# A change to a kernel

A Trainium2 kernel in raw Bass. Each change is traced through the code before it is run; then its result is given, and at the end why.

## The inputs

From the reference program:

~~~python
D_MODEL = 1024
BATCH = 1
SEQ = 128
DEPTH = 1
DEC_BATCH = 1
DEC_SEQ = 256
PAST_LEN = 128
GRID_W = 64
D_MIX = D_MODEL
D_RNN = D_MIX // 2
D_FOURIER = D_MIX - D_RNN
RNN_HEADS = 8
RNN_HEAD_DIM = D_RNN // RNN_HEADS
CONV_W = 4
CONV_LEFT = 2
RG_C = 8.0
FOURIER_GROUPS = 4
FOURIER_GROUP_DIM = D_FOURIER // FOURIER_GROUPS
D_IN = 2 * D_RNN + D_FOURIER
N_GROUPS = 4
EXPERTS_PER_GROUP = 4
N_EXPERTS = N_GROUPS * EXPERTS_PER_GROUP
TOP_K = 2
D_EXPERT = D_MODEL // 2
ALPHA = (2.0 * DEPTH) ** 0.25
BETA = (8.0 * DEPTH) ** -0.25
LN_EPS = 1e-5
N_MOD = 6
kernel_name = "hybrid_rglru_fnet_hmoe_flow_step"
~~~

The reference program's inputs, by name, type and shape:

~~~text
x_prompt: float32 [1, 128, 1024]
x_sample: float32 [1, 256, 1024]
state_rglru: float32 [1, 1, 2, 512]
c: float32 [1, 1024]
c_ctx: float32 [1024]
ln_in_g: float32 [1024]
ln_in_b: float32 [1024]
w_ada: float32 [1, 1024, 6144]
b_ada: float32 [1, 6144]
w_in: float32 [1, 1024, 1536]
conv_w: float32 [1, 4, 512]
conv_b: float32 [1, 512]
rg_wa: float32 [1, 2, 8, 64, 64]
rg_ba: float32 [1, 2, 512]
rg_wi: float32 [1, 2, 8, 64, 64]
rg_bi: float32 [1, 2, 512]
rg_lam: float32 [1, 2, 512]
fn_w: float32 [1, 4, 128, 128]
fn_b: float32 [1, 512]
w_out: float32 [1, 1024, 1024]
ln1_g: float32 [1, 1024]
ln1_b: float32 [1, 1024]
router_g_w: float32 [1, 1024, 4]
router_g_b: float32 [1, 4]
router_e_w: float32 [1, 1024, 16]
router_e_b: float32 [1, 16]
ex_w_gate: float32 [1, 16, 1024, 512]
ex_w_up: float32 [1, 16, 1024, 512]
ex_w_down: float32 [1, 16, 512, 1024]
ln2_g: float32 [1, 1024]
ln2_b: float32 [1, 1024]
~~~

## The kernel

This version passes the check below. Parts that the changes do not touch are left out, as marked.

~~~python
from contextlib import ExitStack
import numpy as np
import concourse.bass as bass
from concourse import mybir
F32 = mybir.dt.float32
F32R = mybir.dt.float32r
BF16 = mybir.dt.bfloat16
U32 = mybir.dt.uint32
I32 = mybir.dt.int32
ALU = mybir.AluOpType
ACT = mybir.ActivationFunctionType
AX = mybir.AxisListType
P = 128
D = 1024
KD = D // P
SEQ = 128
LAT = 256
TOK = SEQ + LAT
NT = TOK // P
DR = D // 2
CR = DR // P
FG = 4
NE = 16
# ... lines 24 to 30 left out
W = SEQ + 3 + LAT + 1
TC = [0, SEQ + 3, SEQ + 3 + P]
# ... lines 33 to 35 left out
UNIT = 4096
RING = 6
NP1 = 17
HALF = P // 2
CAP = P
PASSES = TOK // CAP
YROWS = NE * CAP
FAR = 1e5
C_ID, C_TRI, C_ONE, C_IOTA = 0, 128, 256, 384
# ... lines 45 to 49 left out
F_CH, F_CTX, F_LAT = 0, 256, 512
NDFT = 512 + 2 * 512
A_C, A_CTX, A_BADA, A_LNG, A_LNB, A_CW, A_CB, A_L1G, A_L1B, NA = 0, 8, 16, 64, 72, 80, 96, 100, 108, 116
B_BA, B_BI, B_LAM, B_ST, B_FB, NB = 0, 8, 16, 24, 32, 36
# ... lines 54 to 84 left out
def build(nc, t):
    ctx = ExitStack()
    with ctx:
        def sem(name):
            return ctx.enter_context(nc.semaphore(name))
        def at(name, off, shape, dt=F32):
            return nc.alloc_sbuf_tensor_at(name, shape, dt, offset=off)
        base = (nc._sbuf_addr_for_side("left") + 31) // 32 * 32
        RB = UNIT * 4
        ring = [at(f"ring{s}", base + s * RB, [P, UNIT]) for s in range(RING)]
        wlo = [at(f"wlo{s}", base + s * RB, [P, UNIT], F32R) for s in range(RING)]
        o = base + RING * RB
        xn = at("xn", o, [P, NT, D])
# ... lines 98 to 113 left out
        stat = keep("stat", [P, NT, 16])
# ... lines 115 to 117 left out
        posn = keep("posn", [P, PASSES, 2, NT], U32)
        wk = keep("wk", [P, 2, NT])
# ... lines 120 to 133 left out
        h2b = at("h2b", A0, [P, 3, NT, D], BF16)
# ... lines 135 to 145 left out
        ysb = at("ysb", o, [P, D]); o += D * 4
        tt = at("tt", M0, [P, 2, D])
        h2T = at("h2T", M0 + 2 * D * 4, [P, KD, TOK])
        B0 = max(o, M0 + 2 * D * 4 + KD * TOK * 4)
        whi = [at(f"whi{j}", B0 + j * RB, [P, UNIT], F32R) for j in range(3)]
        end = B0 + 3 * RB
        assert end <= base + nc.sbuf_bytes_remaining
        hT = at("hT", B0, [P, KD, W])
        mixT = at("mixT", B0, [P, CR, TOK])
# ... lines 155 to 160 stand in the diff
        Z = at("Z", o, [P, 2, NT, 2 * P]); o += 2 * NT * 2 * P * 4
        dft = at("dft", o, [P, NDFT]); o += NDFT * 4
        fnw = at("fnw", o, [P, FG, P]); o += FG * P * 4
        hfb = at("hfb", o, [P, 2, W]); o += 2 * W * 4
        assert o <= end
        rows = at("rows", B0 + RB, [P, 8, D])
        o = A0
        gtmp = at("gtmp", o, [P, 3, 4, W])
        pos = at("pos", o, [P, 2, D])
# ... lines 170 to 177 left out
        rowB = at("rowB", B0 + 2 * RB + P * 4, [P, P])
        y12 = at("y12", base, [P, 2, NT, D])
        fin = at("fin", base + 2 * NT * D * 4, [P, NT, D])
        ln2 = at("ln2", base + 3 * NT * D * 4, [P, 2, D])
        PS = ctx.enter_context(nc.psum_tensor("PS", [P, 8, 512], F32))
        Y_dram = [nc.dram_tensor(f"y_rows{pb}", (YROWS, D), F32, kind="Internal").ap() for pb in range(PASSES)]
        s = {n: sem(n) for n in (
            "const_in rowA_in rowB_in x_in pos_in lnin_in wbd_in smallw_in ln1_in ln2_in rtr_in "
            "cols_ps cols_sb cond_done zeroed ln_xhat xT_ps xT_sb mrow_sb modT_ps mod_sb cm_done h_done "
# ... lines 187 to 195 stand in the diff
        def need(eng, name, value):
            if isinstance(value, int) and value <= 0:
                return
            eng.wait_ge(s[name], value)
        def p1_loaded(eng, u):
            slot = (u + 1) % RING
            eng.wait_ge(ring_in[slot], 16 * ((u + 1) // RING + (slot > 0)))
# ... lines 203 to 207 left out
        p1_units = ([(ada, SH1 * D), (ada, SH1 * D + 512), (ada, SC1 * D), (ada, SC1 * D + 512)]
                    + [(win, 0), (win, 1024), (win, 512)]
# ... lines 210 to 215 stand in the diff
        ada_order = [SH1, SC1, G1, SH2, SC2, G2]
        experts = [
# ... lines 218 to 221 left out
        def passes(eng, body, after_counts):
            body(0)
            after_counts()
            most = eng.value_load(cnt[0:1, 0:1], min_val=0, max_val=TOK)
# ... lines 226 to 238 left out
        def pairs(eng, prologue, body, pb):
            ge0 = pb * NE
            prologue(ge0)
            for p in range(2):
                body(ge0 + p, p, pb * (NE // 2), p, False)
            with eng.Fori(1, NE // 2 - 1) as it:
                for p in range(2):
                    body(ge0 + it * 2 + p, it * 2 + p, pb * (NE // 2) + it, p, False)
            for p in range(2):
                body(ge0 + NE - 2 + p, NE - 2 + p, pb * (NE // 2) + NE // 2 - 1, p, p == 1)
        @block.sync
        def _(sp):
# ... lines 251 to 272 left out
            with sp.Fori(1, NE // 2) as it:
                for p in range(2):
                    load(it * 2 + p, it * 2 + p, p, False)
            sp.wait_ge(s["route_done"], 1)
            most = sp.value_load(cnt[0:1, 0:1], min_val=0, max_val=TOK)
            with sp.Fori(1, PASSES) as pb:
                with sp.If(most > pb * CAP):
                    with sp.Fori(0, NE // 2) as it:
                        for p in range(2):
                            load(pb * NE + it * 2 + p, it * 2 + p, p, False)
            sp.wait_ge(s["passes_done"], 1)
# ... lines 284 to 290 stand in the diff
        @block.scalar
        def _(act):
            n_step = [0]
            def root(n):
                i = n % NT
                act.wait_ge(s["var_done"], n + 1)
                act.activation(stat[:, i, 13:14], stat[:, i, 13:14], ACT.Sqrt).then_inc(s["root_done"], 1)
            def link(ins):
                n_step[0] += 1
                ins.then_inc(s["act_step"], 1)
                act.wait_ge(s["act_step"], n_step[0])
# ... lines 302 to 339 left out
            def gate(it):
                c, d = it // 2, it % 2
                q = it % 4
                act.wait_ge(s["gate_ps"], it + 1)
                if it >= 4:
                    act.wait_ge(s["scan_done"], it - 3)
                if it >= 2:
                    act.wait_ge(s["rec_v"], it - 1)
                tr, a_, q_, v_ = rtmp[:, it % 2], gtmp[:, 0, q], gtmp[:, 1, q], gtmp[:, 2, q]
                if it == 0:
                    act.wait_ge(s["xn_done"], NT)
                link(act.activation(tr, PS[:, 4, 0:W], ACT.Tanh, bias=bga[:, 4 * d + c:4 * d + c + 1], scale=0.5))
                act.activation(q_, PS[:, 5, 0:W], ACT.Tanh, bias=bga[:, 8 + 4 * d + c:9 + 4 * d + c], scale=0.5)\
                    .then_inc(s["gate_act"], 1)
                sc = spl[:, 5, 4 * d + c:4 * d + c + 1]
                act.activation(v_, tr, ACT.Tanh, bias=sc, scale=sc).then_inc(s["ta_done"], 1)
                act.activation(a_, tr, ACT.Exp, bias=sc, scale=sc).then_inc(s["ta_done"], 1)
                act.wait_ge(s["ta_done"], 2 * it + 2)
                act.activation(tr, a_, ACT.Square).then_inc(s["sq_done"], 1)
                if q == 3:
                    act.wait_ge(s["rec_v"], it + 1)
                    act.activation(gtmp[:, 2], gtmp[:, 2], ACT.Sqrt, scale=-1.0).then_inc(s["mult_done"], 1)
            for w in range(12):
                if w % 4 == 3:
                    act.wait_ge(s["p1_used"], 5 + w // 4)
# ... lines 365 to 367 left out
                src = PS[:, w % 4, 0:W]
                if w < 4:
# ... lines 370 to 379 stand in the diff
                    act.copy(Z[:, c % 2, 0:2, :], PS[:, 6, :].rearrange("p (i n) -> p i n", n=256))
                    act.copy(Z[:, c % 2, 2, :], PS[:, 7, 0:256]).then_inc(s["z_sb"], 1)
                    act.wait_ge(s["gelu_t"], c + 1)
                    act.activation(xpad[:, c, 0:W], xpad[:, c, 0:W], ACT.Tanh, scale=float(np.sqrt(2 / np.pi)))\
# ... lines 384 to 386 left out
            act.wait_ge(s["yr_done"], CR)
            for r in range(6):
                act.wait_ge(s["row_ps"], r + 1)
                act.copy(rows[:, r, :], PS[:, 6:8, :].rearrange("p a n -> p (a n)")).then_inc(s["row_sb"], 1)
                if r == 0:
                    for k, n in enumerate(("ln1_g", "ln1_b")):
# ... lines 393 to 416 stand in the diff
                    if h == 0:
                        act.wait_ge(ring_in[3 * p + j], q * 16 + 16 * ((NP1 + 1) // RING + (3 * p + j > 0)))
                        need(act, "unit_used", ge * 3 + (j - 2))
                    a, b = halves[h]
                    act.copy(whi[j][:, a:b], ring[3 * p + j][:, a:b]).then_inc(s["hi_done"], 1)
            def x_hi(ge, n):
                def copy(dst, src):
                    act.wait_ge(s["x_disp"], ge + 1)
                    need(act, "unit_used", ge * 3 - 1)
                    act.copy(dst, src).then_inc(s["xs_hi"], 1)
                fork(act, n,
                     lambda: copy(xsH[:, :, 0:HALF], PS[:, 0, :].rearrange("p (k n) -> p k n", n=HALF)),
# ... lines 429 to 434 stand in the diff
                    act.activation(rt[:, 6, :, 0:NG], rt[:, 5, :, 0:NG], ACT.Exp).then_inc(s["pos_pool"], 1)
                    act.activation(rs[:, 5, :], rs[:, 4, :], ACT.Exp).then_inc(s["pos_pool"], 1)
                    act.wait_ge(s["h2_done"], NT)
                split_hi(ge, q, 0, 1)
                if isinstance(ge, int):
# ... lines 440 to 442 left out
                if isinstance(ge, int):
# ... lines 444 to 447 left out
            def body(ge, e, q, p, last, pb):
# ... lines 449 to 459 left out
                def hidden_few():
                    act.wait_ge(s["ht_ps"], ge + 1)
                    need(act, "unit_used", ge * 3)
                    act.activation(sgT[:, :, :], PS[:, 4, 0:KF * HALF].rearrange("p (k n) -> p k n", n=HALF), ACT.Tanh,
                                   scale=0.5).then_inc(s["ht_act"], 1)
# ... lines 465 to 468 left out
                def rows_few():
                    act.wait_ge(s["unit_used"], ge * 3 + 3)
                    need(act, "y_stored", ge * 16)
                    act.copy(ylow[:, :], PS[HALF:CAP, 5:7, :].rearrange("p a n -> p (a n)"))
                    act.copy(ysb[0:HALF, :], PS[0:HALF, 5:7, :].rearrange("p a n -> p (a n)")).then_inc(s["y_sb"], 1)
                def rows_many():
                    act.wait_ge(s["unit_used"], ge * 3 + 3)
                    need(act, "y_stored", ge * 16)
                    act.copy(ysb[:, :], PS[:, 5:7, :].rearrange("p a n -> p (a n)")).then_inc(s["y_sb"], 1)
                fork(act, n, gate_few, gate_many)
                if not last:
                    split_hi(ge + 1, q1, 1 - p, 0)
                fork(act, n, hidden_few, hidden_many)
                if not last:
                    split_hi(ge + 1, q1, 1 - p, 1, (0,))
                    x_hi(ge + 1, n1)
                    split_hi(ge + 1, q1, 1 - p, 1, (1,))
# ... lines 486 to 493 stand in the diff
            n_norm = [0]
            def step(ins):
                n_step[0] += 1
                ins.then_inc(s["dve_step"], 1)
# ... lines 498 to 516 stand in the diff
            dve.tensor_copy(cols[:, :], PS[:, 0, 0:NA + NB]).then_inc(s["cols_sb"], 1)
            dve.wait_ge(s["cols_sb"], 1)
# ... lines 519 to 558 left out
            for k in range(KD):
                for q, (c0, n) in enumerate(SEG):
                    last = dve.tensor_scalar(hT[:, k, c0:c0 + n], hT[:, k, c0:c0 + n], cmod[:, 0, k, q:q + 1],
# ... lines 562 to 577 left out
            for b in range(2):
# ... lines 579 to 588 left out
                for it in range(4 * b, 4 * b + 4):
                    c, d = it // 2, it % 2
                    for n, (c0, m) in enumerate(SEG):
                        st = cols[:, NA + B_ST + 4 * d + c:NA + B_ST + 4 * d + c + 1] if n else 0.0
# ... lines 593 to 602 left out
                    dve.tensor_copy(stin[:, 4 * d + c:4 * d + c + 1], hfb[:, d, edge:edge + 1]).then_inc(s["state_done"], 1)
# ... lines 604 to 616 left out
            dve.wait_ge(s["p1_used"], 7)
            for c in range(CR):
# ... lines 619 to 623 left out
                dve.nop().then_inc(s["yr_done"], 1)
# ... lines 625 to 630 left out
            b1col = cols[:, A_L1B:A_L1B + KD].unsqueeze(2).broadcast_to([P, KD, 2])
            link(dve.tensor_scalar(sc2, sc2, 1.0, None, ALU.add))
# ... lines 633 to 670 stand in the diff
                                   rb[:, :].unsqueeze(1).broadcast_to([P, NT, 20]), ALU.add))
            gl, el = lg[:, :, 0:NG], lg[:, :, NG:]
# ... lines 673 to 681 left out
            dve.wait_ge(s["st_ps"], 1)
            dve.tensor_copy(strow[0:8, :], PS[0:8, 2, 128:256]).then_inc(s["st_row"], 1)
# ... lines 684 to 730 left out
            def split_lo(ge, p, j, hs=(0, 1)):
                for h in hs:
                    a, b = h * UNIT // 2, (h + 1) * UNIT // 2
                    dve.wait_ge(s["hi_done"], ge * 6 + (2 * j + h + 1))
                    dve.tensor_tensor(wlo[3 * p + j][:, a:b], ring[3 * p + j][:, a:b], whi[j][:, a:b].bitcast(F32),
                                      ALU.subtract).then_inc(s["lo_done"], 1)
# ... lines 737 to 740 left out
                    dve.tensor_tensor(dst, src, high.bitcast(F32), ALU.subtract).then_inc(s["xs_ready"], 1)
# ... lines 742 to 746 left out
            def choose(ge, e, pb):
# ... lines 748 to 751 left out
                dve.tensor_tensor(sel[:, :, :], i0.unsqueeze(1).broadcast_to([P, NT, CAP]),
                                   ra.unsqueeze(2).broadcast_to([P, NT, CAP]), ALU.is_equal).then_inc(s["sel_ready"], 1)
            def prologue(ge, pb):
                if isinstance(ge, int):
                    dve.wait_ge(s["route_done"], 1)
                choose(ge, 0, pb)
                if isinstance(ge, int):
                    positions()
                n = tokens_of(dve, 0, pb)
# ... lines 761 to 767 stand in the diff
                def up_few():
                    dve.wait_ge(s["unit_used"], ge * 3 + 2)
                    need(dve, "ht_ps", ge)
                    dve.tensor_copy(hid[:, :], PS[:, 3, :]).then_inc(s["u_done"], 1)
                def up_many():
                    dve.wait_ge(s["unit_used"], ge * 3 + 2)
                    dve.wait_ge(s["g_done"], ge + 1)
                    need(dve, "ht_ps", ge)
                    dve.scalar_tensor_tensor(out=hid[:, :], in0=sg[:, :], scalar=1.0, in1=PS[:, 2, :], op0=ALU.add,
                                             op1=ALU.mult).then_inc(s["silu_done"], 1)
                    dve.wait_ge(s["silu_done"], ge + 1)
                    dve.scalar_tensor_tensor(out=hid[:, :], in0=hid[:, :], scalar=0.5, in1=PS[:, 3, :], op0=ALU.mult,
                                             op1=ALU.mult).then_inc(s["u_done"], 1)
                def hidden_few():
                    dve.wait_ge(s["ht_act"], ge + 1)
# ... lines 783 to 790 left out
                    dve.tensor_copy(hTH[:, :, 0:HALF], hidT[:, :, :]).then_inc(s["hth_done"], 1)
                    dve.wait_ge(s["hth_done"], ge + 1)
                    dve.tensor_tensor(hTH[:, :, HALF:CAP], hidT[:, :, :], hTH[:, :, 0:HALF].bitcast(F32), ALU.subtract)\
                        .then_inc(s["hts_ready"], 1)
                def hidden_many():
                    dve.nop().then_inc(s["hid_done"], 1)
                    dve.nop().then_inc(s["hth_done"], 1)
                    dve.wait_ge(s["ht_act"], ge + 1)
                    dve.tensor_tensor(hTL[:, :, :], PS[:, 4, :].rearrange("p (k n) -> p k n", n=CAP),
                                      hTH[:, :, :].bitcast(F32), ALU.subtract).then_inc(s["hts_ready"], 1)
                if not last:
                    choose(ge + 1, e + 1, pb)
                fork(dve, n, up_few, up_many)
                if not last:
                    split_lo(ge + 1, 1 - p, 0, (0,))
                fork(dve, n, hidden_few, hidden_many)
                if not last:
# ... lines 808 to 830 stand in the diff
            def link(ins):
                n_step[0] += 1
                ins.then_inc(s["pool_step"], 1)
                pool.wait_ge(s["pool_step"], n_step[0])
# ... lines 835 to 841 left out
            pool.memset(hT[:, :, W - 1:W], 0.0).then_inc(s["zeroed"], 1)
# ... lines 843 to 871 left out
            pool.wait_ge(s["y_zeroed"], 16)
# ... lines 873 to 876 left out
            pool.wait_ge(s["ln1_in"], 32)
            for i in range(NT):
                pool.wait_ge(s["h2_done"], i + 1)
                link(pool.tensor_tensor(xn[:, i, :], xn[:, i, :], rows[:, 6, :], ALU.mult))
                pool.tensor_tensor(xn[:, i, :], xn[:, i, :], rows[:, 7, :], ALU.add).then_inc(s["x1_done"], 1)
            pool.wait_ge(s["st_row"], 1)
# ... lines 883 to 891 stand in the diff
                        pool.wait_ge(s["y_sum"], ge + 1)
                        pool.dma_start(Y_dram[pb][bass.ds(e * CAP, HALF)], ysb[0:HALF, :]).then_inc(s["y_stored"], 16)
                    def many():
                        pool.nop().then_inc(s["y_sum"], 1)
# ... lines 896 to 902 stand in the diff
            for pb in range(1, PASSES):
# ... lines 904 to 923 stand in the diff
            ones = cst[:, C_ONE:C_ONE + P]
# ... lines 925 to 929 left out
            def ada_sums(n, u):
                p1_loaded(pe, u)
                w = unit3(ring[(u + 1) % RING])
# ... lines 933 to 936 left out
                for k in range(KD):
                    j = k % 4
                    mm = pe.matmul(PS[32 * j:32 * j + 32, ABANK[n], :], cond32[:, k, :], w[:, k, :],
                                   start=(k < 4), stop=(k >= 4))
                mm.then_inc(s["p1_used"], 1)
            def ada_cols(n):
# ... lines 943 to 946 left out
                for q in range(4):
                    mm = pe.matmul(PS[:, 7, 2 * (c0 + q):2 * (c0 + q) + 2], mrow[:, q * P:(q + 1) * P],
                                   cst[:, C_SUM:C_SUM + 2], start=True, stop=True)
                mm.then_inc(s["modT_ps"], 1)
            for i in range(NT):
# ... lines 952 to 954 left out
                for k in range(KD):
                    mm = pe.transpose(PS[:, 2 * i + k // 4, (k % 4) * P:(k % 4 + 1) * P], xn[:, i, k * P:(k + 1) * P], ident)
# ... lines 957 to 964 left out
            def project(w):
# ... lines 966 to 972 left out
                for k in range(KD):
                    if w == 0:
                        pe.wait_ge(s["h_done"], k + 1)
                    mm = pe.matmul(PS[:, w % 4, 0:W], wt[:, k, (w % 4) * P:(w % 4 + 1) * P], hT[:, k, :],
                                   start=(k == 0), stop=(k == KD - 1))
                mm.then_inc(s["p1_used" if w % 4 == 3 else "win_ps"], 1)
            def chan_dft(g):
# ... lines 980 to 986 left out
                for i in range(NT):
                    out = PS[:, 6, i * 256:(i + 1) * 256] if i < 2 else PS[:, 7, 0:256]
                    mm = pe.matmul(out, xf[:, g, TC[i]:TC[i] + P], dft[:, F_CH:F_CH + 256], start=True, stop=True)
                mm.then_inc(s["z_ps"], 1)
            def pos_dft(g):
# ... lines 992 to 999 left out
                for m in range(2):
                    for h in range(2):
                        mm = pe.matmul(PS[:, 4, SEQ:TOK], z[:, 1 + m, h * P:(h + 1) * P],
# ... lines 1003 to 1005 left out
            def fourier_out(g):
                pe.wait_ge(s["f_sb"], g + 1)
                need(pe, "yf_sb", g)
                pe.matmul(PS[:, 5, 0:TOK], fnw[:, g, :], FTs[:, g % 2, :], start=True, stop=True).then_inc(s["yf_ps"], 1)
            def gate(it):
                c, d = it // 2, it % 2
                pe.wait_ge(s["conv_done"], c + 1)
                if it == 0:
                    pe.wait_ge(s["wbd_in"], 64)
                    pe.wait_ge(s["mrow_sb"], 4)
                else:
                    pe.wait_ge(s["gate_act"], it)
                for gi in range(2):
                    mm = pe.matmul(PS[:, 4 + gi, 0:W], wbd[:, 8 * gi + 4 * d + c, :], xc[:, c, :],
                                   start=True, stop=True)
# ... lines 1021 to 1029 stand in the diff
                    chan_dft(w - 8)
                if w > 8:
                    fourier_out(w - 9)
            pos_dft(FG - 1)
            pe.wait_ge(s["z_sb"], FG)
            ada_sums(4, 7)
            fourier_out(FG - 1)
            pe.wait_ge(s["f_sb"], FG)
# ... lines 1038 to 1041 left out
            def row(r, j, q):
                if r > 0:
                    pe.wait_ge(s["row_sb"], r)
                else:
                    pe.wait_ge(s["mod_sb"], 10)
                if r == 2:
                    pe.wait_ge(s["mod2_done"], 1)
                for k in range(KD):
                    mm = pe.matmul(PS[:, 6 + k // 4, (k % 4) * P:(k % 4 + 1) * P],
# ... lines 1051 to 1077 stand in the diff
                for k in range(KD):
                    mm = pe.matmul(PS[:, 0, 20 * i:20 * i + 20], h2T[:, k, i * P:(i + 1) * P], wr[:, k, :],
                                   start=(k == 0), stop=(k == KD - 1))
                return mm
            pe.wait_ge(s["row_sb"], 6)
# ... lines 1083 to 1085 left out
            ada_sums(11, 16)
            ada_cols(11)
# ... lines 1088 to 1095 stand in the diff
            pe.wait_ge(s["assign_done"], 1)
            for i in range(NT + 1):
                for j in range(min(i, NT - 1) + 1):
                    mm = pe.matmul(PS[:, 1, NE * i:NE * (i + 1)], cst[:, C_TRI:C_TRI + P] if j == i else ones,
                                   rt[:, 3, j, :], start=(j == 0), stop=(j == min(i, NT - 1)))
            mm.then_inc(s["rank_ps"], 1)
            def dispatch(ge, n):
                pe.wait_ge(s["sel_ready"], ge + 1)
                need(pe, "xs_ready", ge)
                def tokens(slots):
                    per = 512 // slots
                    for k in range(KD):
                        out = PS[:, k // per, (k % per) * slots:(k % per + 1) * slots]
                        for m in range(3 * NT):
                            part, i = m // NT, m % NT
                            mm = pe.matmul(out, h2b[:, 2 - part, i, k * P:(k + 1) * P],
# ... lines 1112 to 1114 left out
            def prologue(ge, pb):
                if isinstance(ge, int):
                    pe.wait_ge(s["h2b3"], NT)
                    pe.wait_ge(s["route_done"], 1)
                dispatch(ge, tokens_of(pe, 0, pb))
            def body(ge, e, q, p, last, pb):
                n = tokens_of(pe, e, pb)
                n1 = None if last else tokens_of(pe, e + 1, pb)
                def products(out, xh, xl, wh, wl, kk, width):
                    n_h = width // 512
                    trio = [(xh, wh), (xh, wl)] + ([(xl, wh)] if xl is not None else [])
                    for k in range(kk):
                        for m, (x, w) in enumerate(trio):
                            for h in range(n_h):
                                mm = pe.matmul(out[h], x[:, k, :], w[:, k, h * 512:(h + 1) * 512],
                                               start=(k == 0 and m == 0), stop=(k == kk - 1 and m == len(trio) - 1))
# ... lines 1131 to 1137 stand in the diff
                            need(pe, "u_done", ge)
                        products([PS[:, 2 + j, :]], xsH, xsL if many else None, unit3(whi[j]), unit3(wlo[3 * p + j]), KD, 512)
                def turn(many):
                    pe.wait_ge(s["g_done"], ge + 1)
                    pe.wait_ge(s["u_done"], ge + 1)
                    need(pe, "hts_ready", ge)
                    if many:
                        for k in range(KF):
                            mm = pe.transpose(PS[:, 4, k * P:(k + 1) * P], hid[:, k * P:(k + 1) * P], ident)
                    else:
                        for x, bank in ((sg, 4), (hid, 7)):
                            for k in range(KF):
                                mm = pe.matmul(PS[:, bank, k * HALF:(k + 1) * HALF], x[:, k * P:(k + 1) * P],
                                               cst[:, C_TWO:C_TWO + HALF], start=True, stop=True)
# ... lines 1152 to 1158 stand in the diff
                def whole(many):
                    first(many)
                    turn(many)
                fork(pe, n, lambda: whole(False), lambda: whole(True))
                if not last:
# ... lines 1164 to 1170 stand in the diff
                                   modT[:, G2 * KD + k, q:q + 1].broadcast_to([P, P]), ident, start=True, stop=True)
            mm.then_inc(s["g2_ps"], 1)
# ... lines 1173 to 1200 left out
~~~

## The check

Each version is built for the chip and then run in the instruction-level simulator with its race detector on. The run must end, and the outputs must be finite and agree with the reference within bounds. A version can fail by a data race, a semaphore race, a deadlock, NaN or inf, wrong values, a read of memory that it has not written, or a refusal by the build. The simulator fills memory that was never written with NaN and refuses most reads of bytes that still belong to an earlier tile.

## Change 1, to the kernel above

~~~diff
--- before.py
+++ after.py
@@ -155,6 +155,9 @@
         FTs = at("FTs", B0 + KD * W * 4, [P, 2, TOK])
         rtmp = at("rtmp", B0 + KD * W * 4, [P, 2, W])
         assert KD * W * 4 + 2 * W * 4 <= RB
+        tt3 = at("tt3", B0 + 8192, [P, D])
+        assert CR * TOK * 4 <= 8192 and 8192 + D * 4 <= KD * W * 4
+        tts = [tt[:, 0, :], tt[:, 1, :], tt3[:, :]]
         o = B0 + RB
         gr = at("gr", o, [P, CR, W]); o += CR * W * 4
         xf = at("xf", o, [P, FG, W]); o += FG * W * 4
@@ -187,9 +190,10 @@
             "win_ps win_sb conv_done gate_ps gate_act rec_v mult_done q_done ta_done sq_done scan_done gelu_t gelu_th gelu_done yr_done "
             "z_ps z_sb f_ps f_sb yf_ps yf_sb row_ps row_sb mix_ps xn_done xn_pool mixsum x1n x1_done h2_done "
             "h2b1 mod2_done h2r h2b2 h2b3 h2T_ps h2T_sb lg_ps assign_done rank_ps route_done pos_pool "
-            "p1_used unit_used hi_done lo_done sel_ready x_disp xs_hi xs_ready g_done u_done silu_done hid_done hth_done ht_act "
-            "ht_ps hts_ready y_sb y_sum y_stored y_zeroed passes_done gathered gathered0 gathered1 gathered2 g2_ps fin_act fin_done out_done var_done root_done state_done st_ps st_row st_out "
+            "p1_used unit_used hi_done lo_done lo_pool sel_ready x_disp xs_hi xs_ready g_done u_done silu_done hid_done hth_done ht_act "
+            "ht_ps hts_ready y_sb y_sum y_stored y_zeroed passes_done gathered g2_ps fin_y1 fin_stat fin_norm fin_mul fin_done fin_last banks_free out_done var_done root_done state_done st_ps st_row st_out "
             "dve_step act_step pool_step").split()}
+        gathered_in = [[sem(f"gathered_in{pb}_{i}") for i in range(NT)] for pb in range(PASSES)]
         ring_in = [sem(f"ring_in{k}") for k in range(RING)]
         def unit3(buf, n=512):
             return buf[:, :].rearrange("p (k n) -> p k n", n=n)
@@ -210,6 +214,7 @@
                     + [(ada, G1 * D), (ada, G1 * D + 512), (ada, SH2 * D), (ada, SH2 * D + 512),
                        (ada, SC2 * D), (ada, SC2 * D + 512)]
                     + [(wout, 0), (wout, 512)] + [(ada, G2 * D), (ada, G2 * D + 512)])
+        GATES_AFTER = {4: (0, 1), 5: (2, 3), 7: (4, 5), 8: (6, 7)}
         ADA_GROUPS = [4, 6, 10, 12]
         ADA_UNIT = [0, 1, 2, 3, 7, 8, 9, 10, 11, 12, 15, 16]
         ABANK = [6, 4] * 5 + [6, 6]
@@ -284,7 +289,10 @@
             for r, n in enumerate(("ln2_g", "ln2_b")):
                 sp.dma_start(ln2[:, r, :], t[n].partition_broadcast(P)).then_inc(s["ln2_in"], 16)
             for i in range(NT):
-                sp.wait_ge(s["fin_done"], i + 1)
+                if i < NT - 1:
+                    sp.wait_ge(s["fin_done"], i + 1)
+                else:
+                    sp.wait_ge(s["fin_last"], 1)
                 dst = t["y_prompt"][0] if i == 0 else t["y_sample"][0, (i - 1) * P:i * P]
                 sp.dma_start(dst, fin[:, i, :]).then_inc(s["out_done"], 16)
             sp.wait_ge(s["out_done"], 16 * NT)
@@ -370,10 +378,11 @@
                     act.copy(xpad[:, c, 2:2 + W], src).then_inc(s["win_sb"], 1)
                 elif w < 8:
                     act.copy(xf[:, c, :], src).then_inc(s["win_sb"], 1)
-                    gate(2 * c)
-                    gate(2 * c + 1)
                 else:
                     act.copy(gr[:, c, :], src).then_inc(s["win_sb"], 1)
+                for it in GATES_AFTER.get(w, ()):
+                    gate(it)
+                if w >= 8:
                     act.wait_ge(s["z_ps"], c + 1)
                     if c >= 2:
                         act.wait_ge(s["f_ps"], c - 1)
@@ -393,24 +402,23 @@
                         act.dma_start(rows[:, 6 + k, :], t[n].partition_broadcast(P)).then_inc(s["ln1_in"], 16)
             def h2_copies(i):
                 act.wait_ge(s["h2_done"], i + 1)
-                act.copy(h2b[:, 0, i, :], tt[:, i % 2, :]).then_inc(s["h2b1"], 1)
+                act.copy(h2b[:, 0, i, :], tts[i]).then_inc(s["h2b1"], 1)
                 act.wait_ge(s["h2T_ps"], i + 1)
                 act.copy(h2T[:, :, i * P:(i + 1) * P], PS[:, 2 * i:2 * i + 2, :].rearrange("p a (k n) -> p (a k) n", n=P))\
                     .then_inc(s["h2T_sb"], 1)
             def h2_second(i):
                 act.wait_ge(s["h2r"], i + 1)
-                act.copy(h2b[:, 1, i, :], tt[:, i % 2, :]).then_inc(s["h2b2"], 1)
+                act.copy(h2b[:, 1, i, :], tts[i]).then_inc(s["h2b2"], 1)
             root(NT)
+            root(NT + 1)
             ada_rows(10)
             h2_copies(0)
-            root(NT + 1)
             ada_rows(11)
             h2_copies(1)
-            h2_second(0)
             root(NT + 2)
             h2_copies(2)
-            h2_second(1)
-            h2_second(2)
+            for i in range(NT):
+                h2_second(i)
             halves = [(0, UNIT // 2), (UNIT // 2, UNIT)]
             def split_hi(ge, q, p, j, hs=(0, 1)):
                 for h in hs:
@@ -429,6 +437,8 @@
                      lambda: copy(xsH[:, :, :], PS[:, 0:2, :].rearrange("p a (k n) -> p (a k) n", n=CAP)))
             def prologue(ge, pb):
                 q = ge // 2
+                if isinstance(ge, int):
+                    act.wait_ge(s["h2b3"], NT)
                 split_hi(ge, q, 0, 0)
                 if isinstance(ge, int):
                     act.wait_ge(s["assign_done"], 1)
@@ -486,8 +496,21 @@
                     split_hi(ge + 1, q1, 1 - p, 2)
                 fork(act, n, rows_few, rows_many)
             passes(act, lambda pb: pairs(act, lambda ge: prologue(ge, pb), lambda *a: body(*a, pb), pb), lambda: None)
-            for i in range(NT):
+            def share(i):
+                act.wait_ge(gathered_in[0][i], 32)
+                act.wait_ge(s["gathered"], i + 1)
+                act.activation(fin[:, i, :], y12[:, 0, i, :], ACT.Copy, scale=wk[:, 0, i:i + 1]).then_inc(s["fin_y1"], 1)
+            def normal(i):
                 root(2 * NT + i)
+                act.wait_ge(s["fin_stat"], i + 1)
+                act.activation(fin[:, i, :], fin[:, i, :], ACT.Identity, scale=stat[:, i, 13:14],
+                               bias=stat[:, i, 14:15]).then_inc(s["fin_norm"], 1)
+            share(0)
+            share(1)
+            normal(0)
+            share(2)
+            normal(1)
+            normal(2)
         @block.vector
         def _(dve):
             n_step = [0]
@@ -498,19 +521,23 @@
             def link(ins):
                 step(ins)
                 dve.wait_ge(s["dve_step"], n_step[0])
-            def norm_stats(x, i, st):
+            def norm_var(x, st):
                 step(dve.bn_stats(st[:, 0:6], x[:, 0:512]))
                 link(dve.bn_stats(st[:, 6:12], x[:, 512:1024]))
                 link(dve.bn_aggr(st[:, 12:14], st[:, 0:12].rearrange("p (a b) -> p a b", b=6)))
                 dve.tensor_scalar(st[:, 13:14], st[:, 13:14], LN_EPS, None, ALU.add).then_inc(s["var_done"], 1)
+            def norm_root(st):
                 n_norm[0] += 1
                 dve.wait_ge(s["root_done"], n_norm[0])
                 link(dve.reciprocal(st[:, 13:14], st[:, 13:14]))
+            def norm_stats(x, st):
+                norm_var(x, st)
+                norm_root(st)
             for i in range(NT):
                 dve.wait_ge(s["x_in"], 16 * NT)
                 if i > 0:
                     dve.wait_ge(s["xn_pool"], i)
-                norm_stats(xn[:, i, :], i, stat[:, i, :])
+                norm_stats(xn[:, i, :], stat[:, i, :])
                 dve.tensor_scalar(xn[:, i, :], xn[:, i, :], stat[:, i, 12:13], stat[:, i, 13:14],
                                   ALU.subtract, ALU.mult).then_inc(s["ln_xhat"], 1)
             dve.wait_ge(s["cols_ps"], 1)
@@ -633,38 +660,37 @@
             link(dve.tensor_tensor(cmod[:, 1], sc2, b1col, ALU.mult))
             link(dve.tensor_tensor(sh2, sh2, cmod[:, 1], ALU.add))
             dve.tensor_tensor(sc2, sc2, g1col, ALU.mult).then_inc(s["mod2_done"], 1)
-            dve.wait_ge(s["row_sb"], 6)
+            dve.wait_ge(s["row_sb"], 2)
             dve.wait_ge(s["xn_done"], NT)
-            dve.wait_ge(s["ln1_in"], 32)
-            def low_parts(i):
-                dve.wait_ge(s["h2b1"], i + 1)
-                dve.wait_ge(s["h2T_ps"], i + 1)
-                dve.wait_ge(s["h2_done"], i + 1)
-                dve.tensor_tensor(tt[:, i % 2, :], tt[:, i % 2, :], h2b[:, 0, i, :], ALU.subtract).then_inc(s["h2r"], 1)
-                dve.wait_ge(s["h2b2"], i + 1)
-                dve.wait_ge(s["h2r"], i + 1)
-                dve.tensor_tensor(h2b[:, 2, i, :], tt[:, i % 2, :], h2b[:, 1, i, :], ALU.subtract).then_inc(s["h2b3"], 1)
+            def low_parts():
+                for i in range(NT):
+                    dve.wait_ge(s["h2b1"], i + 1)
+                    dve.wait_ge(s["h2T_ps"], i + 1)
+                    dve.wait_ge(s["h2_done"], i + 1)
+                    dve.tensor_tensor(tts[i], tts[i], h2b[:, 0, i, :], ALU.subtract).then_inc(s["h2r"], 1)
+                for i in range(NT):
+                    dve.wait_ge(s["h2b2"], i + 1)
+                    dve.wait_ge(s["h2r"], i + 1)
+                    dve.tensor_tensor(h2b[:, 2, i, :], tts[i], h2b[:, 1, i, :], ALU.subtract).then_inc(s["h2b3"], 1)
             for i in range(NT):
                 if i < NT - 1:
                     dve.wait_ge(s["mix_ps"], i + 1)
                 else:
                     dve.wait_ge(s["p1_used"], 15)
-                x, m = xn[:, i, :], tt[:, i % 2, :]
-                if i >= 2:
-                    low_parts(i - 2)
-                    dve.wait_ge(s["h2b3"], i - 1)
+                x, m = xn[:, i, :], tts[i]
                 link(dve.tensor_tensor(m, PS[:, 2 * i:2 * i + 2, :].rearrange("p a n -> p (a n)"),
                                        rows[:, 1 if i else 0, :], ALU.mult))
                 link(dve.scalar_tensor_tensor(out=x, in0=x, scalar=ALPHA, in1=m, op0=ALU.mult, op1=ALU.add))
-                norm_stats(x, i, stat[:, i, :])
+                norm_stats(x, stat[:, i, :])
                 link(dve.tensor_scalar(x, x, stat[:, i, 12:13], stat[:, i, 13:14], ALU.subtract, ALU.mult))
                 q = 1 if i else 0
+                if i == 0:
+                    dve.wait_ge(s["row_sb"], 6)
                 link(dve.tensor_tensor(m, x, rows[:, 2 + q, :], ALU.mult))
                 dve.tensor_tensor(m, m, rows[:, 4 + q, :], ALU.add).then_inc(s["h2_done"], 1)
             for n in range(10, 12):
                 mod_out(n)
-            low_parts(1)
-            low_parts(2)
+            low_parts()
             dve.wait_ge(s["lg_ps"], 1)
             dve.wait_ge(s["rtr_in"], 64)
             link(dve.tensor_tensor(lg[:, :, :], PS[:, 0, 0:NT * 20].rearrange("p (i n) -> p i n", n=20),
@@ -761,7 +787,7 @@
                 split_lo(ge, 0, 0)
                 x_lo(ge, n)
                 split_lo(ge, 0, 1)
-                split_lo(ge, 0, 2)
+                split_lo(ge, 0, 2, (0,))
             def body(ge, e, q, p, last, pb):
                 n = tokens_of(dve, e, pb)
                 n1 = None if last else tokens_of(dve, e + 1, pb)
@@ -808,23 +834,40 @@
                     split_lo(ge + 1, 1 - p, 0, (1,))
                     x_lo(ge + 1, n1)
                     split_lo(ge + 1, 1 - p, 1)
-                    split_lo(ge + 1, 1 - p, 2)
+                    split_lo(ge + 1, 1 - p, 2, (0,))
             passes(dve, lambda pb: pairs(dve, lambda ge: prologue(ge, pb), lambda *a: body(*a, pb), pb), lambda: None)
-            dve.wait_ge(s["g2_ps"], 1)
-            dve.wait_ge(s["ln2_in"], 32)
-            for i in range(NT):
-                dve.wait_ge(s["gathered"], 1)
+            dve.nop().then_inc(s["banks_free"], 1)
+            def residual(i):
+                dve.wait_ge(s["fin_y1"], i + 1)
                 m = fin[:, i, :]
-                link(dve.tensor_scalar(m, y12[:, 0, i, :], wk[:, 0, i:i + 1], None, ALU.mult))
                 link(dve.scalar_tensor_tensor(out=m, in0=y12[:, 1, i, :], scalar=wk[:, 1, i:i + 1], in1=m,
                                               op0=ALU.mult, op1=ALU.add))
                 b = 2 if i else 0
+                if i == 0:
+                    dve.wait_ge(s["g2_ps"], 1)
                 link(dve.tensor_tensor(m, m, PS[:, b:b + 2, :].rearrange("p a n -> p (a n)"), ALU.mult))
                 link(dve.scalar_tensor_tensor(out=m, in0=xn[:, i, :], scalar=ALPHA, in1=m, op0=ALU.mult, op1=ALU.add))
-                norm_stats(m, i, stat[:, i, :])
-                link(dve.tensor_scalar(m, m, stat[:, i, 12:13], stat[:, i, 13:14], ALU.subtract, ALU.mult))
-                link(dve.tensor_tensor(m, m, ln2[:, 0, :], ALU.mult))
-                dve.tensor_tensor(m, m, ln2[:, 1, :], ALU.add).then_inc(s["fin_done"], 1)
+                norm_var(m, stat[:, i, :])
+            def spread(i):
+                st = stat[:, i, :]
+                norm_root(st)
+                dve.scalar_tensor_tensor(out=st[:, 14:15], in0=st[:, 12:13], scalar=-1.0, in1=st[:, 13:14],
+                                         op0=ALU.mult, op1=ALU.mult).then_inc(s["fin_stat"], 1)
+            def scale(i):
+                dve.wait_ge(s["fin_norm"], i + 1)
+                dve.wait_ge(s["ln2_in"], 32)
+                dve.tensor_tensor(fin[:, i, :], fin[:, i, :], ln2[:, 0, :], ALU.mult).then_inc(s["fin_mul"], 1)
+            residual(0)
+            residual(1)
+            spread(0)
+            residual(2)
+            scale(0)
+            spread(1)
+            scale(1)
+            spread(2)
+            scale(2)
+            dve.wait_ge(s["fin_mul"], NT)
+            dve.tensor_tensor(fin[:, 2, :], fin[:, 2, :], ln2[:, 1, :], ALU.add).then_inc(s["fin_last"], 1)
         @block.gpsimd
         def _(pool):
             n_step = [0]
@@ -883,9 +926,15 @@
             pool.dma_start(t["new_state"], strow[0:2 * CR, :]).then_inc(s["st_out"], 16)
             pool.wait_ge(s["st_out"], 16)
             pool.wait_ge(s["route_done"], 2)
+            def split_lo_down(ge, p):
+                pool.wait_ge(s["hi_done"], ge * 6 + 6)
+                pool.tensor_tensor(wlo[3 * p + 2][:, UNIT // 2:], ring[3 * p + 2][:, UNIT // 2:],
+                                   whi[2][:, UNIT // 2:].bitcast(F32), ALU.subtract).then_inc(s["lo_pool"], 1)
             def run(pb):
                 def body(ge, e, q, p, last):
                     n = tokens_of(pool, e, pb)
+                    if not last:
+                        split_lo_down(ge + 1, 1 - p)
                     def few():
                         pool.wait_ge(s["y_sb"], ge + 1)
                         pool.tensor_tensor(ysb[0:HALF, :], ysb[0:HALF, :], ylow[:, :], ALU.add).then_inc(s["y_sum"], 1)
@@ -896,7 +945,7 @@
                         pool.wait_ge(s["y_sb"], ge + 1)
                         pool.dma_start(Y_dram[pb][bass.ds(e * CAP, CAP)], ysb[:, :]).then_inc(s["y_stored"], 16)
                     fork(pool, n, few, many)
-                pairs(pool, lambda ge: None, body, pb)
+                pairs(pool, lambda ge: split_lo_down(ge, 0), body, pb)
                 pool.wait_ge(s["y_stored"], pb * (16 * NE) + 16 * NE)
             run(0)
             most = pool.value_load(cnt[0:1, 0:1], min_val=0, max_val=TOK)
@@ -904,20 +953,25 @@
                 with pool.If(most > pb * CAP):
                     run(pb)
             pool.nop().then_inc(s["passes_done"], 1)
-            def gather(pb, name):
-                for i in range(NT):
-                    for q in range(2):
-                        pool.indirect_dma_start(
-                            out=y12[:, q, i, :], out_offset=None, in_=Y_dram[pb],
-                            in_offset=bass.IndirectOffsetOnAxis(ap=posn[:, pb, q, i:i + 1], axis=0),
-                            bounds_check=YROWS - 1, oob_is_err=False,
-                        ).then_inc(s[name], 16)
-                pool.wait_ge(s[name], 16 * 2 * NT)
-            gather(0, "gathered0")
-            for pb in range(1, PASSES):
-                with pool.If(most > pb * CAP):
-                    gather(pb, f"gathered{pb}")
-            pool.nop().then_inc(s["gathered"], 1)
+            def gather(pb, i):
+                for q in range(2):
+                    pool.indirect_dma_start(
+                        out=y12[:, q, i, :], out_offset=None, in_=Y_dram[pb],
+                        in_offset=bass.IndirectOffsetOnAxis(ap=posn[:, pb, q, i:i + 1], axis=0),
+                        bounds_check=YROWS - 1, oob_is_err=False,
+                    ).then_inc(gathered_in[pb][i], 16)
+            for i in range(NT):
+                gather(0, i)
+                for pb in range(1, PASSES):
+                    with pool.If(most > pb * CAP):
+                        pool.wait_ge(gathered_in[pb - 1][i], 32)
+                        gather(pb, i)
+                        pool.wait_ge(gathered_in[pb][i], 32)
+                pool.nop().then_inc(s["gathered"], 1)
+            pool.wait_ge(s["ln2_in"], 32)
+            for i in range(NT - 1):
+                pool.wait_ge(s["fin_mul"], i + 1)
+                pool.tensor_tensor(fin[:, i, :], fin[:, i, :], ln2[:, 1, :], ALU.add).then_inc(s["fin_done"], 1)
         @block.tensor
         def _(pe):
             ident = cst[:, C_ID:C_ID + P]
@@ -1021,9 +1075,8 @@
                 mm.then_inc(s["gate_ps"], 1)
             for w in range(12):
                 project(w)
-                if 4 <= w < 8:
-                    gate(2 * (w - 4))
-                    gate(2 * (w - 4) + 1)
+                for it in GATES_AFTER.get(w, ()):
+                    gate(it)
                 if w > 8:
                     pos_dft(w - 9)
                 if w >= 8:
@@ -1051,27 +1104,29 @@
                                    modT[:, j * KD + k, q:q + 1].broadcast_to([P, P]), ident, start=True, stop=True)
                 mm.then_inc(s["row_ps"], 1)
             order = [(G1, 0), (G1, 1), (SC2, 0), (SC2, 1), (SH2, 0), (SH2, 1)]
-            def mix(h):
-                p1_loaded(pe, 13 + h)
-                for i in range(NT):
+            pe.wait_ge(s["yf_sb"], FG)
+            n_row = 0
+            for i in range(NT):
+                for h in range(2):
+                    if i == 0:
+                        p1_loaded(pe, 13 + h)
                     for n, c in enumerate((4, 5, 6, 7, 0, 1, 2, 3)):
                         x = mixT[:, c, i * P:(i + 1) * P] if c < CR else yfs[:, c - CR, i * P:(i + 1) * P]
                         if h == 0 and i == 0 and c < CR:
                             pe.wait_ge(s["yr_done"], c + 1)
                         mm = pe.matmul(PS[:, 2 * i + h, :], x,
                                        unit3(ring[(14 + h) % RING])[:, c, :], start=(n == 0), stop=(n == KD - 1))
-                    if i == NT - 1:
-                        mm.then_inc(s["p1_used"], 1)
-                    elif h == 1:
-                        mm.then_inc(s["mix_ps"], 1)
-                    row(3 * h + i, *order[3 * h + i])
-            pe.wait_ge(s["yf_sb"], FG)
-            mix(0)
-            mix(1)
+                        if n == KD - 1 and i == NT - 1:
+                            mm.then_inc(s["p1_used"], 1)
+                        elif n == KD - 1 and h == 1:
+                            mm.then_inc(s["mix_ps"], 1)
+                        if n % 4 == 3 and n_row < 6 and (i, h) != (0, 0):
+                            row(n_row, *order[n_row])
+                            n_row += 1
             def h2_cols(i):
                 pe.wait_ge(s["h2_done"], i + 1)
                 for k in range(KD):
-                    mm = pe.transpose(PS[:, 2 * i + k // 4, (k % 4) * P:(k % 4 + 1) * P], tt[:, i % 2, k * P:(k + 1) * P], ident)
+                    mm = pe.transpose(PS[:, 2 * i + k // 4, (k % 4) * P:(k % 4 + 1) * P], tts[i][:, k * P:(k + 1) * P], ident)
                 mm.then_inc(s["h2T_ps"], 1)
             def logits(i):
                 pe.wait_ge(s["h2T_sb"], i + 1)
@@ -1088,8 +1143,8 @@
             h2_cols(1)
             pe.wait_ge(s["rtr_in"], 64)
             logits(0)
+            logits(1)
             h2_cols(2)
-            logits(1)
             logits(2).then_inc(s["lg_ps"], 1)
             pe.wait_ge(s["state_done"], 8)
             pe.transpose(PS[0:8, 2, 128:256], stin[:, 0:8], ident).then_inc(s["st_ps"], 1)
@@ -1131,7 +1186,7 @@
                     mm.then_inc(s["unit_used"], 1)
                 def first(many):
                     for j in range(2):
-                        pe.wait_ge(s["lo_done"], ge * 6 + (2 * j + 2))
+                        pe.wait_ge(s["lo_done"], ge * 5 + (2 * j + 2))
                         if j == 0:
                             pe.wait_ge(s["xs_ready"], ge + 1)
                             need(pe, "g_done", ge)
@@ -1152,7 +1207,8 @@
                     mm.then_inc(s["ht_ps"], 1)
                 def down(many):
                     pe.wait_ge(s["hts_ready"], ge + 1)
-                    pe.wait_ge(s["lo_done"], ge * 6 + 6)
+                    pe.wait_ge(s["lo_done"], ge * 5 + 5)
+                    pe.wait_ge(s["lo_pool"], ge + 1)
                     need(pe, "y_sb", ge)
                     products([PS[:, 5, :], PS[:, 6, :]], hTH, hTL if many else None, unit3(whi[2], D),
                              unit3(wlo[3 * p + 2], D), KF, D)
@@ -1164,7 +1220,7 @@
                     dispatch(ge + 1, n1)
                 fork(pe, n, lambda: down(False), lambda: down(True))
             passes(pe, lambda pb: pairs(pe, lambda ge: prologue(ge, pb), lambda *a: body(*a, pb), pb), lambda: None)
-            pe.wait_ge(s["passes_done"], 1)
+            pe.wait_ge(s["banks_free"], 1)
             for q in range(2):
                 for k in range(KD):
                     mm = pe.matmul(PS[:, 2 * q + k // 4, (k % 4) * P:(k % 4 + 1) * P],
~~~

### Trace

1. The diff, hunk by hunk.
 - `tt3` at `B0 + 8192`; `tts` gives three tiles instead of `i % 2`.
 - Semaphores: `gathered0..2` become nine `gathered_in`; new are `lo_pool`, `fin_y1`, `fin_stat`, `fin_norm`, `fin_mul`, `fin_last`, `banks_free`.
 - `GATES_AFTER` moves gates on ACT and PE (banks 4, 5).
 - SP: the last output waits `fin_last`.
 - ACT: `h2_copies`, `h2_second` and roots are reordered; the prologue waits `h2b3`; `share` and `normal` are new.
 - DVE: `norm_stats` is split, `row_sb` 6 becomes 2 then 6, `ln1_in` goes, `low_parts` moves to the end, `split_lo` of j=2 keeps half 0, and the tail is new.
 - Pool: `split_lo_down`, per-tile `gather`, final additions.
 - PE: mix loop with rows inside (banks 0..7), `logits(1)` before `h2_cols(2)`, `lo_done` counts 5 per expert, `banks_free` before G2.

2. Space of `tt3`. W = 128+3+256+1 = 388, so `hT` takes 8*388*4 = 12416 bytes from B0. `mixT` takes 6144. `tt3` spans 8192..12288, between `mixT` and `FTs`/`rtmp` at 12416. Its first write is DVE's i=2 multiply, after `p1_used` 15; projections reading `hT` ended by 7. It also lies inside `whi[0]` (B0..B0+16384). ACT writes that only after `act.wait_ge(s["h2b3"], NT)`. DVE increments `h2b3` after its last read of `tts[2]`, itself after `h2T_ps` 3 and `h2b2` 3, which cover PE and ACT readers. Closed.

3. Gates. PE: project 4, gates 0,1; project 5, gates 2,3; projects 6, 7, gates 4,5; project 8, gates 6,7. ACT: copy w, then the same gates. Can project 8 starve? It reuses bank 0, freed by copy 4, which precedes gate 0. ACT's gate 3 waits `rec_v` 4 and gate 4 waits `scan_done` 1; the order among gates is unchanged. At w=8, ACT runs gates 6,7 before `z_ps` 1, and PE runs them before `chan_dft(0)`. Could `pos_dft(0)` overwrite bank 4 early, or the `FTs` write overlap `rtmp`? `pos_dft(0)` consumes Z. ACT writes Z after gate 7, which waited `rec_v` 8. The waits inside `pos_dft` and DVE's rec lines are left out; the printed order leaves no visible cycle.

4. Mix loop. First trip, i=0 h=0, has no row. i=0 h=1: row 0 after n=3, row 1 after n=7. i=1 h=0: rows 2, 3. i=1 h=1: rows 4, 5. i=2: none. Six rows, in ACT's order. Does a row in an open accumulation group clear its bits? Mix writes bank 2i+h, 0 to 5; rows write 6 and 7. The Trainium skill's PSUM page says `first_mm` clears only its own bank and quadrants, so the group stands. `p1_used` goes 14 at i=2 h=0 and 15 at h=1, as DVE expects. Row 2 waits `mod2_done`, incremented before DVE's `row_sb` wait, so no cycle. Bank 4 is written at i=2, after row 0's `mod_sb` 10, so its ada sums are consumed.

5. DVE rows. i=0 reads row 0 and i=1, 2 read row 1: covered by `row_sb` 2. Rows 2 to 5 are read after `row_sb` 6 at i=0. Who needed `ln1_in` on DVE? Rows 6 and 7 are read only by Pool, after its own `pool.wait_ge(s["ln1_in"], 32)`.

6. Roots and h2. ACT takes roots 3 and 4 (`var_done` 4, 5) before ada rows 10. DVE reaches `var_done` 5 from mix i=1, which needs nothing later from ACT. PE's `h2_cols(2)` waits `h2_done` 3, which needs root 5, issued after `h2_copies(1)`; that needs `h2T_ps` 2, given before `logits(0)`. `logits(1)` waits `h2T_sb` 2, also from `h2_copies(1)`. No cycle. Logits write bank 0 after ACT's copy out of it. In `low_parts`, DVE's `h2r` 1..3 lead ACT's `h2b2` 1..3, then `h2b3`. ACT's new prologue wait is met, since DVE needs only `h2_second` there.

7. Expert counts. DVE adds 2+2+1 = 5 to `lo_done` per expert. Expert 0: PE waits 2, 4, 5; expert 7: 37, 39, 40; expert 15: 77, 79, 80. Pool adds one in the prologue and one per body except the last, 16 a pass, against `ge + 1`. Halves: DVE takes [0, 2048) and Pool [2048, 4096), disjoint.
 Pool's operands sit in SBUF, with the same dtypes DVE used. `wlo` shares the address of `ring`, so the subtraction is in place; ACT's read of that half precedes `hi_done` ge*6+6. `whi[2]` is rewritten only after `unit_used` ge*3, behind `lo_pool`. SP's slot wait is left out; PE also reads those bytes as `wlo`, so a release by `unit_used` would cover Pool.

8. Could Pool's placement deadlock? In body ge, Pool first waits `hi_done` (ge+1)*6+6. ACT gives it after `unit_used` ge*3+3, that is after PE's down(ge), which needs `lo_pool` ge+1, already given in body ge-1 (the prologue for 0), and `y_sb` ge. ACT's rows(ge) then needs `y_stored` ge*16, Pool's store of ge-1, earlier in Pool's stream. The last body skips the split. Pass 1 starts at ge 16 with hi count 102, matching 16*6+6. No cycle.

9. `banks_free`. It sits on a DVE `nop`. The Trainium skill's PSUM page warns that a nop's increment is no completion signal. Does G2 then overwrite live banks 0..3? Banks 0, 1 are read before `xs_ready`, bank 2 before `g_done` or `u_done`, bank 3 before `u_done`. PE itself waited for all of these at the last expert. Rows read banks 5, 6. Closed by PE's own waits.

10. Gather. Two DMAs per tile share a semaphore, and every wait is for the full 32. With pass 1 taken, Pool waits pass 0's 32, gathers, waits 32, then the nop. ACT waits both `gathered_in[0][i]` 32 and `gathered` i+1, so both routes are covered. `y12` and `fin` lie over ring slots that PE has left, since Pool waited for all `y_stored`.

11. Tail order. ACT: share 0, 1, normal 0, share 2, normal 1, 2. DVE: residual 0, 1, spread 0, residual 2, scale 0, spread 1, scale 1, spread 2, scale 2. `var_done` reaches 7, 8, 9; roots 6, 7, 8 wait 7, 8, 9; `n_norm` counts 7, 8, 9 in spreads. Residual 2 waits `fin_y1` 3, after normal 0, which needs spread 0, already issued. `fin_norm` 1 precedes scale 0, and normal 1 needs spread 1 after it.
 Does anything read `stat` early? The reciprocal is a `link`; column 14 is then written with `fin_stat`, which ACT awaits. Values: x*r + (-mean*r) equals (x-mean)*r. ACT's overwrite of `fin` follows `var_done`, behind the linked `bn_stats`.

12. Outputs. Pool adds for i=0, 1 after `fin_mul` i+1 and `ln2_in` 32. DVE adds i=2 after `fin_mul` 3. SP waits `fin_done` 1, 2 and `fin_last` 1. The x1 rows in `xn` reach DVE through Pool's `gathered`, ACT and `fin_y1`. `ACT.Copy` takes a [P,1] scale and no pointer bias; the ScalarE page allows a per-partition scale.

13. Weighing. No printed line gives an unordered access, a wrong count or a cycle. The riskiest new access is Pool's in-place half of `wlo`, closed by `hi_done` ge*6+6 before it and `pe.wait_ge(s["lo_pool"], ge + 1)` after it. Next is `tt3` under `whi[0]`, closed by the `h2b3` wait. Residual doubt sits in the left-out gate and SP lines. The forecast is a pass.

Verdict before the run: it passes the check (chance of passing: 87 in 100).

### Result

The version passed the check.

## Why change 1 passed

A near version deadlocked:

~~~text
DeadlockException: Deadlock detected!
simulate(): machine quiescent with 46 timeline(s) still parked — deadlock:
  core 0 I-1770: parked on SemWait { wait: SyncWait { sync_type: semaphore, id: 196, ant_name: Some("root_done"), wait_mode: sem_ge_imm, wait_value: Some(6), wait_reg: None }, receive_overhead_ns: 7 }
  core 0 I-2919: parked on SemWait { wait: SyncWait { sync_type: semaphore, id: 152, ant_name: Some("h2_done"), wait_mode: sem_ge_imm, wait_value: Some(3), wait_reg: None }, receive_overhead_ns: 35 }
[cut]
~~~

From that version to this one (the hunks that bear on the fault; 8 others are left out):

~~~diff
--- before.py
+++ after.py
@@ -410,11 +414,10 @@
             ada_rows(10)
             h2_copies(0)
-            h2_second(0)
             ada_rows(11)
             h2_copies(1)
             root(NT + 2)
-            h2_second(1)
             h2_copies(2)
-            h2_second(2)
+            for i in range(NT):
+                h2_second(i)
             halves = [(0, UNIT // 2), (UNIT // 2, UNIT)]
             def split_hi(ge, q, p, j, hs=(0, 1)):
@@ -643,12 +663,14 @@
             dve.wait_ge(s["row_sb"], 2)
             dve.wait_ge(s["xn_done"], NT)
-            def low_parts(i):
-                dve.wait_ge(s["h2b1"], i + 1)
-                dve.wait_ge(s["h2T_ps"], i + 1)
-                dve.wait_ge(s["h2_done"], i + 1)
-                dve.tensor_tensor(tts[i], tts[i], h2b[:, 0, i, :], ALU.subtract).then_inc(s["h2r"], 1)
-                dve.wait_ge(s["h2b2"], i + 1)
-                dve.wait_ge(s["h2r"], i + 1)
-                dve.tensor_tensor(h2b[:, 2, i, :], tts[i], h2b[:, 1, i, :], ALU.subtract).then_inc(s["h2b3"], 1)
+            def low_parts():
+                for i in range(NT):
+                    dve.wait_ge(s["h2b1"], i + 1)
+                    dve.wait_ge(s["h2T_ps"], i + 1)
+                    dve.wait_ge(s["h2_done"], i + 1)
+                    dve.tensor_tensor(tts[i], tts[i], h2b[:, 0, i, :], ALU.subtract).then_inc(s["h2r"], 1)
+                for i in range(NT):
+                    dve.wait_ge(s["h2b2"], i + 1)
+                    dve.wait_ge(s["h2r"], i + 1)
+                    dve.tensor_tensor(h2b[:, 2, i, :], tts[i], h2b[:, 1, i, :], ALU.subtract).then_inc(s["h2b3"], 1)
             for i in range(NT):
                 if i < NT - 1:
@@ -669,6 +691,5 @@
             for n in range(10, 12):
                 mod_out(n)
-            for i in range(NT):
-                low_parts(i)
+            low_parts()
             dve.wait_ge(s["lg_ps"], 1)
             dve.wait_ge(s["rtr_in"], 64)
~~~

The tightest place is the order of ACT's roots and second copies. DVE now runs `low_parts()` only after its whole mix loop, so `h2r` cannot rise before the i=2 `norm_stats`, which waits for `root_done` 6. That count comes from ACT's `root(NT + 2)`. ACT's `h2_second(i)` waits for `h2r` i + 1, so it must not stand before that root.

This version issues `root(NT + 2)`, then `h2_copies(2)`, and only then `for i in range(NT): h2_second(i)`. Nothing ahead of the root waits for `h2r`.

The near version had `h2_second(0)` between `h2_copies(0)` and `ada_rows(11)`. ACT waited there for `h2r` 1, DVE waited for `root_done` 6, and ACT's root stood behind its own wait. The message shows the wait for `root_done` 6 and one for `h2_done` 3, which that norm leads to; the ACT member of the cycle is likely in the cut part. DVE's order is the same in both versions up to that point, so the moved `h2_second` calls are what separates them here. The two-loop form of `low_parts` is not what breaks the cycle, since it still follows the mix loop.

The deciding rule comes from the code: each engine's wait blocks everything after it on that engine. The message agrees.

On a chip. No chip run of this version is shown, and a pass in the simulator leaves that open.

The trace in hindsight. The forecast was right. Step 6 decided it: it set `h2_done` 3 behind root 5, set that root after `h2_copies(1)`, and had `h2r` 1..3 lead `h2b2` 1..3. It did not say that `h2_second` must follow `root(NT + 2)`, and step 13 ranked Pool's half of `wlo` and `tt3` as riskier. The recounts hold: 12416 bytes for `hT`, `lo_done` 37, 39, 40 for expert 7, `hi_done` 102 for ge 16, `var_done` 7, 8, 9 in the tail. Step 3 rested on left-out recurrence and `pos_dft` lines, step 7 on SP's left-out slot wait; the pass settles both for the simulator only.

To carry over. When work on one engine is deferred past a loop, list each wait on another engine that needs its increments, and check that none of them stands ahead of an instruction which the loop itself waits for, here `h2_second` against `root(NT + 2)`.
